# A change to a kernel

A Trainium2 kernel in raw Bass. Each change is traced through the code before it is run; then its result is given, and at the end why.

## The inputs

From the reference program:

~~~python
D_MODEL = 1024
BATCH = 1
SEQ = 128
DEPTH = 1
DEC_BATCH = 1
DEC_SEQ = 512
PAST_LEN = 128
GRID_W = 64
N_HEADS = 8
QK_DIM = 64
V_DIM = 2 * QK_DIM
QK_COLS = N_HEADS * 2 * QK_DIM
V_COLS = N_HEADS * V_DIM
AXIS_DIM = QK_DIM // 2
ROPE_BASE = 10000.0
CONV_W = D_MODEL
CONV_K = 3
N_GROUPS = 4
EXPERTS_PER_GROUP = 4
N_EXPERTS = N_GROUPS * EXPERTS_PER_GROUP
TOP_K = 2
D_EXPERT = 512
Q_BLOCK = 128
IN_COLS = 3 * CONV_W + 2 * QK_COLS + V_COLS + 2 * D_MODEL
EPS = 1e-6
kernel_name = "hybrid_diffusion_conv_diffattn_hmoe_step"
_drawn_inputs = setup_inputs
def setup_inputs(seed: int = 0) -> dict:
    key = jax.random.key(seed)
    ks = jax.random.split(key, 32)
    f32 = jnp.float32
    def nrm(k, shape, scale=1.0):
        return jax.random.normal(k, shape, f32) * scale
    d = D_MODEL
    return {
        "x_prompt": nrm(ks[0], (BATCH, SEQ, d)),
        "x_sample": nrm(ks[1], (DEC_BATCH, DEC_SEQ, d)),
        "cache_k": nrm(ks[2], (DEC_BATCH, DEPTH, PAST_LEN, N_HEADS, 2, QK_DIM)),
        "cache_v": nrm(ks[3], (DEC_BATCH, DEPTH, PAST_LEN, N_HEADS, V_DIM)),
        "c": nrm(ks[4], (DEC_BATCH, d)),
        "c_ctx": nrm(ks[5], (d,)),
        "w_ada": nrm(ks[6], (DEPTH, d, 6 * d), d ** -0.5),
        "b_ada": nrm(ks[7], (DEPTH, 6 * d), 0.02),
        "norm1_g": 1.0 + nrm(ks[8], (DEPTH, d), 0.02),
        "w_in": nrm(ks[9], (DEPTH, d, IN_COLS), d ** -0.5),
        "conv_w": nrm(ks[10], (DEPTH, CONV_K, CONV_W), CONV_K ** -0.5),
        "w_conv_out": nrm(ks[11], (DEPTH, CONV_W, d), CONV_W ** -0.5),
        "q_norm_g": 1.0 + nrm(ks[12], (DEPTH, QK_DIM), 0.02),
        "k_norm_g": 1.0 + nrm(ks[13], (DEPTH, QK_DIM), 0.02),
        "lambda_q1": nrm(ks[14], (DEPTH, QK_DIM), 0.1),
        "lambda_k1": nrm(ks[15], (DEPTH, QK_DIM), 0.1),
        "lambda_q2": nrm(ks[16], (DEPTH, QK_DIM), 0.1),
        "lambda_k2": nrm(ks[17], (DEPTH, QK_DIM), 0.1),
        "subln_g": 1.0 + nrm(ks[18], (DEPTH, V_DIM), 0.02),
        "w_attn_out": nrm(ks[19], (DEPTH, V_COLS, d), V_COLS ** -0.5),
        "w_o": nrm(ks[20], (DEPTH, d, d), d ** -0.5),
        "norm2_g": 1.0 + nrm(ks[21], (DEPTH, d), 0.02),
        "w_grp": nrm(ks[22], (DEPTH, d, N_GROUPS), d ** -0.5),
        "b_grp": nrm(ks[23], (DEPTH, N_GROUPS), 0.01),
        "w_exp": nrm(ks[24], (DEPTH, d, N_EXPERTS), d ** -0.5),
        "b_exp": nrm(ks[25], (DEPTH, N_EXPERTS), 0.01),
        "w1": nrm(ks[26], (DEPTH, N_EXPERTS, d, D_EXPERT), d ** -0.5),
        "w3": nrm(ks[27], (DEPTH, N_EXPERTS, d, D_EXPERT), d ** -0.5),
        "w2": nrm(ks[28], (DEPTH, N_EXPERTS, D_EXPERT, d), D_EXPERT ** -0.5),
    }
def setup_inputs(seed=0):
    import zlib
    import numpy as np
    out = dict(_drawn_inputs(seed))
    spreads = {}
    factors = {'q_norm_g': 6.288,
     'k_norm_g': 2.826,
     'lambda_q1': 8.0,
     'lambda_q2': 4.457,
     'lambda_k2': 3.253,
     'subln_g': 13.319,
     'b_grp': 15.51,
     'b_exp': 14.283,
     'cache_k': 8.0,
     'cache_v': 8.0,
     'norm2_g': 3.943}
    for name, (base, spread) in spreads.items():
        noise = np.random.default_rng([zlib.crc32(name.encode()), seed]).standard_normal(out[name].shape)
        drawn = base * np.exp(spread * noise) if base else spread * noise
        out[name] = __import__('jax').numpy.asarray(drawn.astype(out[name].dtype))
    for name, factor in factors.items():
        out[name] = (out[name] * factor).astype(out[name].dtype)
    return out
~~~

## The kernel

This version passes the check below. Parts that the changes do not touch are left out, as marked.

~~~python
import math
from contextlib import ExitStack
import numpy as np
import concourse.bass as bass
from concourse import mybir
P = 128
D = 1024
N_LAT = 512
N_CTX = 128
T = N_LAT + N_CTX
NT = T // P
CTX = NT - 1
KT = D // P
HEADS = 8
QK = 64
# ... lines 16 to 20 left out
EXPERTS = 16
# ... lines 22 to 24 left out
SLOTS = 128
SLOT_BITS = 7
CHUNKS = T // SLOTS
# ... lines 28 to 32 left out
LANE = 64
LAST_PAIR = 5
ADA_PAIRS = [(0, 2), (1, 3), (4, 5), (6, 7), (8, 9), (10, 11)]
# ... lines 36 to 89 left out
    return sum(item(i) is not None and not is_wide(i) for i in range(n))
def psum_jobs():
    def xT(k):
        return ("xT", k, "dve" if k % 2 == 0 else "act")
    def T(z):
        return [("qkT", z, "act")]
    def products(m, a, *inside):
        jobs = []
# ... lines 98 to 103 left out
    jobs = [xT(1), xT(0), xT(3), ("ada", 0, "act"), ("adaT", 0, "dve"), xT(2), xT(5), xT(4), ("ada", 1, "act"), xT(7), ("adaT", 1, "dve"), xT(6)]
    for g in range(GROUPS):
# ... lines 106 to 123 left out
        jobs += products(3 * g + 2, 0, ("p1", T(z + 3)), ("p7", [("adaT", 4, "dve")] if g == 0 else []), ("p5", T(z + 4)),
                         ("p2", [("kcT", g, "act")]))
    for j in range(2 * NT):
        if j:
# ... lines 128 to 139 stand in the diff
_count = {"dve": 0, "act": 0}
for _j in [INDEX[name] for name in START_EMPTIED] + list(range(len(START_EMPTIED), len(JOBS))):
# ... lines 142 to 144 left out
def job_bank(j):
    if j < INDEX[("qk", 0)]:
        return START_BANK[JOBS[j][:2]]
    if j < INDEX[("wo", 0)]:
        return (j - INDEX[("prod", (3 * (j >= INDEX[("qk", 2 * NT)]) + 2, 0, "p4"))] + 6) % 8
    return 2 * ((j - INDEX[("wo", 0)]) % 4)
def banks_of(j):
# ... lines 152 to 157 stand in the diff
QUADS = COUPLES // 2
WHOLE = COUPLES - 2
TILES = COUPLES + QUADS
TABLE = TILES + EXPERTS * CHUNKS
# ... lines 162 to 175 left out
def down_units():
    unit = {("a", 0): 0, ("b", 0): 1, ("a", 1): 2, ("b", 1): 0}
    for t in range(2, COUPLES):
        first, second = (("b", "a") if t + 1 == COUPLES else ("a", "b"))
# ... lines 180 to 196 left out
def build(nc, io):
    f32, i32, u32 = mybir.dt.float32, mybir.dt.int32, mybir.dt.uint32
    ALU, ACT, AX = mybir.AluOpType, mybir.ActivationFunctionType, mybir.AxisListType.X
    mult, add, sub = ALU.mult, ALU.add, ALU.subtract
    with ExitStack() as ctx:
        def sb(name, cols, dt=f32, rows=P):
            return ctx.enter_context(nc.sbuf_tensor(name, [rows, cols], dt))
        def sem(name):
            return ctx.enter_context(nc.semaphore(name))
        ring = sb("weight_ring", W_SLOTS * CH)
        x_sb = sb("x", NT * D)
        cols = sb("cols", COLS)
        rows = sb("rows", ROWS)
        mod = sb("mod", 96)
        rwts = sb("router_weights", KT * 20)
        ident = sb("ident", P)
        ones = sb("ones", P)
# ... lines 214 to 218 left out
        place = sb("place", 2 * NT, u32)
        column = sb("place_column", 2 * NT, u32)
# ... lines 221 to 227 left out
        ramp = sb("ramp", P, u32)
        idx = sb("slot_tokens", TABLE, u32)
        idx_row = sb("slot_rows", TABLE, u32)
        idx_ctx = sb("slot_rows_ctx", TABLE, u32)
# ... lines 232 to 236 left out
        is_ctx = ropeC[:, 0:TABLE]
        w_slot = ropeC[:, TABLE:2 * TABLE]
# ... lines 239 to 242 left out
        comb = sb("pair_weights", 2 * NT)
        pair_vals = sb("pair_values", 2 * NT)
        meta = sb("expert_counts", 64, i32)
        arena = sb("arena", 10240 + 17408)
        psum = ctx.enter_context(nc.psum_tensor("psum", [P, 4096], f32))
        def psum_at(off):
            return psum[:, off:off + 512]
        Z = 10240
        def at(off, n, rows_=P):
            return arena[0:rows_, off:off + n]
# ... lines 253 to 270 left out
        late_psum, late_T_psum, late_rows_psum = psum_at(1536), psum_at(3072), psum_at(3072)
# ... lines 272 to 281 left out
        gate1 = at(Z + 10240, 2048).rearrange("p (v n) -> p v n", v=2)
        t_wo = at(Z + 16256, 512)
        mod2 = at(0, 4096).rearrange("p (s v n) -> p s v n", s=2, v=2)
        h2 = at(Z + 5120, NT * D).rearrange("p (i n) -> p i n", i=NT)
        x2T = at(Z, KT * T).rearrange("p (i k t) -> p i k t", i=NT, k=KT)
        rw_fold = at(4096, 2 * KT * 20).rearrange("p (v k n) -> p v k n", v=2, k=KT)
        r_part, r_bias = at(4416, 40), at(4456, 40)
        rt = [at(Z + 14336 + 200 * i, 200) for i in range(NT)]
        desc16 = at(Z + 15336, 16)
# ... lines 291 to 293 left out
        masks = at(Z + 15412, 2 * NT * EXPERTS).rearrange("p (i j e) -> p i j e", i=NT, j=2)
        rank = at(Z + 15572, 2 * NT)
# ... lines 296 to 309 stand in the diff
        sg, hh = at(Z + 4096, 512), at(Z + 4608, 512)
# ... lines 311 to 320 left out
        late_slot = [slot[1].rearrange("p (k n) -> p k n", k=KT), slot[3].rearrange("p (k n) -> p k n", k=KT)]
        gu_unit = [unit.rearrange("p (k n) -> p k n", k=KT)
# ... lines 323 to 330 stand in the diff
            return psum_at(2048) if t + 1 < COUPLES else psum_at(1024)
        def col(name):
            return cols[:, COL[name][0]:COL[name][0] + COL[name][1]]
        def row(name):
            return rows[:, ROW[name][0]:ROW[name][0] + ROW[name][1]]
        rows_dram, h2_dram, y_dram = io["rows_scratch"], io["h2_scratch"], io["y_scratch"][0:T + P, :]
# ... lines 337 to 349 left out
        s_job = sem("psum_job_done")
        s_emptied = {"dve": sem("emptied_by_dve"), "act": sem("emptied_by_act")}
# ... lines 352 to 355 left out
        s_late, s_late_rows, s_lateT = sem("late_ada_done"), sem("late_rows_copied"), sem("late_rows_transposed")
        s_late_mod, s_late_packT, s_late_out = sem("late_rowpack_ready"), sem("late_rowpack_transposed"), sem("late_rows_stored")
        s_late_copied, s_late_read = sem("late_rowpackT_copied"), sem("late_sums_read")
# ... lines 359 to 379 left out
        s_x2 = sem("x2_ready")
        s_x2ss, s_x2sum, s_x2sd, s_h2, s_h2out = sem("x2_squares"), sem("x2_sums"), sem("x2_sqrt"), sem("h2_ready"), sem("h2_stored")
        s_rpart = sem("router_bias_parts")
# ... lines 383 to 389 stand in the diff
        s_sg, s_sg_half, s_hh, s_hh_half = sem("silu_done"), sem("half_silu_done"), sem("hidden_ready"), sem("half_hidden_ready")
        s_HT, s_HT_half = sem("hidden_transposed"), sem("half_hidden_transposed")
# ... lines 392 to 399 stand in the diff
        s_ofx, s_ofw, s_ofy, s_ofst = sem("more_tokens_gathered"), sem("more_weights_loaded"), sem("more_rows_put"), sem("more_rows_confirmed")
        s_ofr = sem("more_rows_gathered")
        s_outx = sem("x2_stored")
        block = ctx.enter_context(nc.Block())
        def emptied(eng, j):
            who, count = EMPTIED[j]
            eng.wait_ge(s_emptied[who], count)
        def job_done(eng, kind, n):
            eng.wait_ge(s_job, INDEX[(kind, n)] + 1)
        def job_psum(kind, n):
            bank = 512 * job_bank(INDEX[(kind, n)])
            return psum[:, bank:bank + 512 * len(banks_of(INDEX[(kind, n)]))]
# ... lines 412 to 437 left out
        def _(sp):
# ... lines 439 to 512 left out
            for lane, n in enumerate(ADA_PAIRS[LAST_PAIR]):
                sp.dma_start(late_slot[lane], chunk_src(("ada", n))).then_inc(s_w[LATE_SLOT[lane]], 16)
            def expert_at(r):
                return sp.value_load(meta[0:1, 48 + r:49 + r], min_val=0, max_val=EXPERTS - 1)
            def load_gate_up(part, which, t, e):
                unit = GU_UNIT[(part, which, t)]
                sp.dma_start(gu_unit[unit], up_src(io["w1"] if part == "gate" else io["w3"], e)).then_inc(s_gu[unit], 16)
# ... lines 520 to 522 left out
            for i in range(NT - 1):
                sp.wait_ge(s_x2, 2 * i + 2)
# ... lines 525 to 535 stand in the diff
                if t == 1:
                    sp.wait_ge(s_late, 1)
# ... lines 538 to 543 stand in the diff
                load_gate_up("up", "a", t, a)
                if t:
                    sp.wait_ge(s_up_mm, t)
# ... lines 547 to 553 stand in the diff
                elif t:
                    sp.wait_ge(s_d, 2 * out_main(t - 1) + 2)
                load_down("a", t, a)
                if t == 0:
                    sp.wait_ge(s_h2out, 16 * NT)
# ... lines 559 to 595 left out
        def _(pool):
            steps = [0]
            def link(ins):
                steps[0] += 1
                ins.then_inc(s_pool, 1)
                pool.wait_ge(s_pool, steps[0])
# ... lines 602 to 685 left out
            def take_rows(lat, ctx_, signal, value):
                nc.gpsimd.indirect_dma_start(acc, None, io["y_sample"], bass.IndirectOffsetOnAxis(ap=lat, axis=0),
                                             bounds_check=N_LAT - 1, oob_is_err=False).then_inc(signal, 16)
# ... lines 689 to 692 left out
            def put_rows(lat, ctx_, signal):
                nc.gpsimd.indirect_dma_start(io["y_sample"], bass.IndirectOffsetOnAxis(ap=lat, axis=0), acc, None,
                                             bounds_check=N_LAT - 1, oob_is_err=False).then_inc(signal, 16)
# ... lines 696 to 705 stand in the diff
            def add_rows(n, lo, hi, index):
# ... lines 707 to 710 left out
                nc.gpsimd.indirect_dma_start(y_dram, bass.IndirectOffsetOnAxis(ap=index, axis=0), gated[n % 2][lo:hi, :], None,
                                             bounds_check=T + P - 1, compute_op=add).then_inc(s_put, 16)
# ... lines 713 to 771 left out
        def _(act):
# ... lines 773 to 960 left out
            for j in range(2 * NT):
                i, half = divmod(j, 2)
                act.wait_ge(s_x2, j + 1)
                A(h2[:, i, 512 * half:512 * (half + 1)], x_sb[:, D * i + 512 * half:D * i + 512 * (half + 1)], ACT.Square,
                  accum_out=stat[:, j:j + 1]).then_inc(s_x2ss, 1)
                evict("x2T", j, x2T[:, i, 4 * half:4 * half + 4, :], job_psum("x2T", j)[:, 0:512].rearrange("p (k t) -> p k t", k=4))
                if half:
                    act.wait_ge(s_x2sum, i + 1)
# ... lines 969 to 976 stand in the diff
            def tokens_T(n, half=False):
                act.wait_ge(s_T, n + 1)
                A((xgT_half if half else xgT).rearrange("p k s -> p (k s)"), psum[:, 0:1024], ACT.Copy).then_inc(s_xgT, 1)
# ... lines 980 to 1037 left out
        def _(dve):
            V = nc.vector
            steps = [0]
            def link(ins):
                steps[0] += 1
                ins.then_inc(s_dve, 1)
                dve.wait_ge(s_dve, steps[0])
# ... lines 1045 to 1388 left out
            def residual(j):
                i, n = divmod(j, 2)
                if j:
                    dve.wait_ge(s_x2, j)
                job_done(dve, "wo", j)
                V.tensor_tensor(t_wo, job_psum("wo", j)[:, 0:512], gate1[:, int(i == CTX), 512 * n:512 * (n + 1)],
                                mult).then_inc(s_emptied["dve"], 1)
                emptied(dve, INDEX[("wo", j)])
                xs = x_sb[:, D * i + 512 * n:D * i + 512 * (n + 1)]
# ... lines 1398 to 1407 stand in the diff
                dve.wait_ge(s_m2rows, 64)
                link(V.scalar_tensor_tensor(out=h2[:, i, :], in0=x_sb[:, D * i:D * (i + 1)], scalar=rstd(i),
                                            in1=mod2[:, 0, int(i == CTX), :], op0=mult, op1=mult))
            def h2_shifted(i):
                V.tensor_tensor(h2[:, i, :], h2[:, i, :], mod2[:, 1, int(i == CTX), :], add).then_inc(s_h2, 1)
# ... lines 1413 to 1418 left out
            def choose(i):
# ... lines 1420 to 1425 left out
                V.scalar_tensor_tensor(out=logit, in0=job_psum("route", i)[:, 0:20], scalar=rstd(i), in1=r_bias[:, 20 * v:20 * (v + 1)],
                                       op0=mult, op1=add).then_inc(s_emptied["dve"], 1)
# ... lines 1428 to 1447 left out
                ins.then_inc(s_upto, 1)
# ... lines 1449 to 1451 left out
                dve.wait_ge(s_upto, i + 1)
            def ranks(i):
                job_done(dve, "rank", i)
                work = rt[i][:, 68:100].rearrange("p (j e) -> p j e", j=2)
                V.tensor_tensor(work, tile_masks(i), job_psum("rank", i)[:, 0:16].unsqueeze(1).to_broadcast([P, 2, 16]),
                                mult).then_inc(s_emptied["dve"], 1)
# ... lines 1458 to 1466 stand in the diff
                                     sorted_at.unsqueeze(1).to_broadcast([P, 16, 16]), ALU.is_equal))
                wide = at(Z + 14336, 256).rearrange("p (a b) -> p a b", a=16)
# ... lines 1469 to 1516 stand in the diff
                    if j >= 4:
# ... lines 1518 to 1542 stand in the diff
            link(V.scalar_tensor_tensor(out=whole, in0=e_exp, scalar=1.0, in1=gsum, op0=add, op1=mult))
# ... lines 1544 to 1557 stand in the diff
            link(V.tensor_scalar(room, ramp[:, 0:16], 2.0, 32.0, ALU.is_lt, mult))
            link(V.tensor_tensor(over, over, room, sub))
            link(V.tensor_scalar(room, ramp[:, 0:16], 14.0, 32.0, ALU.is_ge, mult))
# ... lines 1561 to 1570 left out
                a, b_ = b_, a
# ... lines 1572 to 1586 stand in the diff
            def gate_difference():
                dve.wait_ge(s_g2rows, 32)
                link(V.tensor_tensor(gate2[:, 1, :], gate2[:, 1, :], gate2[:, 0, :], sub))
            dve.wait_ge(s_wslot, 1)
            def hidden(t):
# ... lines 1592 to 1595 left out
                V.scalar_tensor_tensor(out=hh, in0=up_psum, scalar=w_slot[:, t:t + 1], in1=sg, op0=mult, op1=mult).then_inc(s_hh, 1)
            def hidden_half(t):
                dve.wait_ge(s_sg_half, t + 1)
                if t >= 2:
                    dve.wait_ge(s_HT_half, t - 1)
                lanes = slice(half_base(t), half_base(t) + LANE)
                tile = COUPLES + t // 2
                V.scalar_tensor_tensor(out=hh_half[lanes, :], in0=half_psum(t)[lanes, :], scalar=w_slot[lanes, tile:tile + 1],
                                       in1=sg_half[lanes, :], op0=mult, op1=mult).then_inc(s_hh_half, 1)
# ... lines 1605 to 1614 left out
            def rows_made(n):
                dve.wait_ge(s_gate, n + 1)
                for half in range(2):
                    dve.wait_ge(s_d, 2 * n + half + 1)
# ... lines 1619 to 1627 stand in the diff
                hidden(t)
                hidden_half(t)
# ... lines 1630 to 1646 left out
            for half in range(2):
                dve.wait_ge(s_d, 2 * n + half + 1)
                part = gated[n % 2][:, 512 * half:512 * (half + 1)]
# ... lines 1650 to 1654 left out
            def more(r, c, k):
# ... lines 1656 to 1663 left out
                for half in range(2):
                    dve.wait_ge(s_d, k * 2 + (2 * TILES + half + 1))
                    part = gated[1][:, 512 * half:512 * (half + 1)]
# ... lines 1667 to 1673 left out
        def _(pe):
            mm, tr = nc.tensor.matmul, nc.tensor.transpose
            def open_job(kind, n):
                for before in FREED_BY[INDEX[(kind, n)]]:
                    emptied(pe, before)
                return job_psum(kind, n)
            pe.wait_ge(s_const, 4)
            pe.wait_ge(s_siluc, 1)
            def ada_part(p, ps, steps, srcs):
                for k in steps:
                    for lane, w in enumerate(srcs):
                        last = mm(ps[LANE * lane:LANE * (lane + 1), 0:512], lanes_c[:, k, :], w[:, k, :], start=(k == 0), stop=(k == KT - 1))
                return last
# ... lines 1687 to 1978 left out
            for q in range(FJOBS):
                feature_job(q)
                if q == 2 * FCHUNK[("at", 0)] + 1:
                    pe.wait_ge(s_rpart, 1)
# ... lines 1983 to 1994 stand in the diff
                i, half = divmod(j, 2)
                ps = open_job("x2T", j)
                pe.wait_ge(s_x2, j + 1)
# ... lines 1998 to 2000 left out
                last.then_inc(s_job, 1)
# ... lines 2002 to 2006 left out
            def route(i):
                ps = open_job("route", i)
                route_part(i, ps, 0)
                route_part(i, ps, 1).then_inc(s_job, 1)
            def rank(i):
                ps = open_job("rank", i)
                pe.wait_ge(s_mask, i + 1)
                last = mm(ps[:, 0:16], tri[:, :], rt[i][:, 32:48], start=True, stop=(i == 0))
# ... lines 2015 to 2024 stand in the diff
                ps = open_job("wo", j)
                wo_part(j, ps, 0)
                if j == 2:
                    pe.wait_ge(s_rbias_read, 1)
                if j:
# ... lines 2030 to 2055 stand in the diff
                    every = xg[b].rearrange("p (q k) -> p k q", k=KT)
                    last = tr(psum[:, P * t:P * (t + 1)], every[:, t, :], ident[:, :])
                last.then_inc(s_T, 1)
            def next_tokens(n):
                if n:
                    pe.wait_ge(s_xgT, n)
                tokens_T(n % XG, s_xg[n % XG], 16 * (n // XG + 1))
            def weight_table():
# ... lines 2064 to 2070 stand in the diff
                unit = GU_UNIT[(part, which, t)]
                pe.wait_ge(s_gu[unit], 16 * gate_up_count(part, which, t) + EARLIER[unit])
# ... lines 2073 to 2146 left out
            def half_down(j):
                n = out_half(j)
                pe.wait_ge(s_hhT_half, 2 * j + 2)
                first, second = down_weights("b", 2 * j), down_weights("b", 2 * j + 1)
                for half in range(2):
                    out, cols_ = down_bank(n, half), slice(512 * half, 512 * (half + 1))
                    for k in range(4):
                        for lane, w in enumerate((first, second)):
# ... lines 2155 to 2173 stand in the diff
            next_tokens(2)
            half_hidden_T(0)
            pe.wait_ge(s_late_copied, 1)
            pe.wait_ge(s_shifted, 1)
# ... lines 2178 to 2229 left out
    grid_w, axis = 64, QK // 2
# ... lines 2231 to 2237 left out
def kernel(**inputs):
# ... lines 2239 to 2241 left out
    flat = {name: x[name][0] for name in ("w_ada", "w_in", "w_conv_out", "w_attn_out", "w_o", "w1", "w3", "w2")}
# ... lines 2243 to 2259 left out
    io = {name: nc.dram_tensor("in_" + name, a.shape, f32, kind="ExternalInput").ap() for name, a in arrays.items()}
    outs = {"y_prompt": (N_CTX, D), "y_sample": (N_LAT, D), "new_k": (P, D), "new_v": (P, D)}
    for name, shape in outs.items():
        io[name] = nc.dram_tensor(name, shape, f32, kind="ExternalOutput").ap()
    for name, shape, dt in (("rows_scratch", (64, P), f32), ("h2_scratch", (T, D), f32), ("y_scratch", (PAIRS_ALL, D), f32),
                            ("table_scratch", (SLOTS, EXPERTS * CHUNKS), u32)):
        io[name] = nc.dram_tensor(name, shape, dt, kind="Internal").ap()
# ... lines 2267 to 2270 left out
~~~

## The check

Each version is built for the chip and then run in the instruction-level simulator with its race detector on. The run must end, and the outputs must be finite and agree with the reference within bounds. A version can fail by a data race, a semaphore race, a deadlock, NaN or inf, wrong values, a read of memory that it has not written, or a refusal by the build. The simulator fills memory that was never written with NaN and refuses most reads of bytes that still belong to an earlier tile. The race detector takes semaphore waits and drains, with what follows from them, as order. Queue order serves between TensorE's matmuls and transposes, except in the row-tile case below; on another engine it does not order a compute instruction's write after an earlier compute instruction's read, whatever the distance. It also counts as data races, when nothing orders them, two engines on one PSUM bank and 32-partition quadrant, reads included; two matmuls from different row tiles of one tiling mode into one bank and quadrant; and two Pool instructions in which different Q7 cores both read or both write the same 16 partitions, the cores being counted from each operand's start partition. A wait on an engine's compute instruction covers its earlier compute instructions. Most reads of SBUF or PSUM bytes last written under another tensor's name are refused, padding included.

## Change 1, to the kernel above

~~~diff
--- before.py
+++ after.py
@@ -128,12 +128,13 @@
             jobs.append(("x2T", j - 1, "act"))
         if j >= 4 and j % 2 == 0:
             jobs.append(("rank", (j - 4) // 2, "dve"))
+        if j == 2 * NT - 1:
+            jobs.append(("rank", NT - 2, "dve"))
         jobs.append(("wo", j, "dve"))
         if j >= 2 and j % 2 == 0:
             jobs.append(("route", (j - 2) // 2, "dve"))
     last = NT - 1
-    jobs += [("rank", last - 1, "dve"), ("x2T", 2 * last + 1, "act"), ("route", last, "dve"), ("rank", last, "dve")]
-    return jobs + [("count", 0, "dve")]
+    return jobs + [("x2T", 2 * last + 1, "act"), ("route", last, "dve"), ("rank", last, "dve")]
 JOBS = psum_jobs()
 INDEX = {(kind, n): j for j, (kind, n, _) in enumerate(JOBS)}
 EMPTIED = [None] * len(JOBS)
@@ -152,6 +153,7 @@
     return {job_bank(j), job_bank(j) + 1} if JOBS[j][0] == "xT" else {job_bank(j)}
 FREED_BY = [sorted({max(i for i in range(j) if bank in banks_of(i)) for bank in banks_of(j) if any(bank in banks_of(i) for i in range(j))})
             for j in range(len(JOBS))]
+RULES = 5
 PAIRS = 4
 EMPTY = 1024
 COUPLES = EXPERTS // 2
@@ -296,14 +298,18 @@
         counts, over, scan, scan2 = at(Z + 15680, 16), at(Z + 15696, 16), at(Z + 15712, 32), at(Z + 15744, 32)
         key, sorted_at, room = at(Z + 16768, 16), at(Z + 16784, 16), at(Z + 16800, 16)
         square = at(Z + 16816, 256).rearrange("p (a b) -> p a b", a=16)
-        looked = at(Z + 17072, 2 * NT * EXPERTS).rearrange("p (i e) -> p i e", i=2 * NT)
-        ten = [at(Z + 17232 + 10 * n, 2 * NT) for n in range(17)]
+        rules = at(Z + 17072, RULES * EXPERTS).rearrange("p (v e) -> p v e", v=RULES)
+        found = at(Z + 17152, RULES * 2 * NT).rearrange("p (v n) -> p v n", v=RULES)
+        part16 = [at(Z + 17232 + 16 * n, EXPERTS) for n in range(10)]
+        looked = at(Z, RULES * 2 * NT * EXPERTS).rearrange("p (v n e) -> p v n e", v=RULES, n=2 * NT)
+        ten = [at(Z + 1024 + 10 * n, 2 * NT) for n in range(5)]
         hots = sb("slot_one_hots", (NT - 2) * 2 * SLOTS)
         first_p, second_u, third_u = at(9728, 256), at(9984, 256), hots[:, 512:768]
         lanes_c = hots[:, 0:KT * LANE].rearrange("p (k l) -> p k l", l=LANE)
         hot_homes = [hots[:, 512:768], ropeS[:, 0:256], ropeS[:, 256:512], ropeC[:, 256:512], at(Z + 3584, 2 * SLOTS)]
         slot_hot = [home.rearrange("p (j s) -> p j s", j=2) for home in hot_homes]
-        pair_hot = [at(Z + 15776 + 2 * TABLE * b, 2 * TABLE).rearrange("p (j e) -> p j e", j=2) for b in range(2)]
+        wide_hot = [at(Z + 15776 + 4 * TABLE * b, 4 * TABLE).rearrange("p (j e) -> p j e", j=2) for b in range(2)]
+        pair_hot = [at(Z + 16512 + 2 * TILES * i, 2 * TILES).rearrange("p (j e) -> p j e", j=2) for i in range(NT)]
         xg = [at(1024 * b, 1024) for b in range(XG)]
         xgT_half = at(3072, 1024).rearrange("p (k s) -> p k s", k=KT)
         xgT = at(4096, 1024).rearrange("p (k s) -> p k s", k=KT)
@@ -323,8 +329,9 @@
                    for unit in (slot[2], slot[0], at(5120, CH), x_sb[:, 0:CH], slot[1], slot[3])]
         down_unit = [unit.rearrange("p (k n) -> p k n", k=4) for unit in (at(Z + 10240, CH), at(Z + 5120, CH), at(Z, CH))]
         pair = [psum[:, 1024 * j:1024 * (j + 1)] for j in range(PAIRS)]
-        table_psum = pair[PAIRS - 1][:, 512:512 + TABLE]
-        weight_psum = pair[PAIRS - 2][:, 512:512 + TABLE]
+        table_psum = psum[:, 3584:3584 + TILES]
+        wide_psum = psum[:, 2560:2560 + 2 * TABLE]
+        count_psum = [psum[:, 2816 + 16 * n:2832 + 16 * n] for n in range(2)]
         shifted_psum = psum[:, 3840:3904]
         gate_psum, up_psum, hiddenT_psum = psum_at(1024), psum_at(1536), psum_at(2560)
         def half_psum(t):
@@ -383,7 +390,7 @@
         s_last_rstd, s_last_scaled, s_last_wide = sem("last_tile_rstd"), sem("last_tile_scaled"), sem("last_tile_times_scale")
         s_rexp_in, s_rexp, s_mask, s_hot = sem("route_exp_in"), sem("route_exp"), sem("masks_ready"), sem("one_hots_ready")
         s_ramp, s_table, s_meta = sem("ramp_made"), sem("table_summed"), sem("meta_ready")
-        s_upto, s_order, s_slot = sem("counts_of_tiles_ready"), sem("expert_order_ready"), sem("slot_tokens_ready")
+        s_upto, s_count, s_order, s_slot = sem("counts_of_tiles_ready"), sem("tokens_counted"), sem("expert_order_ready"), sem("slot_tokens_ready")
         s_xg = [sem(f"tokens_gathered{b}") for b in range(XG)]
         s_T, s_xgT = sem("xg_transposed"), sem("xgT_copied")
         s_gate_mm, s_up_mm, s_half_mm = sem("gate_done"), sem("up_done"), sem("half_gate_up_done")
@@ -392,8 +399,8 @@
         s_hhT, s_hhT_half, s_d = sem("hiddenT_copied"), sem("half_hiddenT_copied"), sem("down_done")
         s_gate, s_prod = sem("slot_gates_ready"), sem("y_gated")
         s_whot, s_wtable, s_wslot = sem("weight_rows_ready"), sem("weights_summed"), sem("slot_weights_ready")
-        s_rows_of, s_rows_f, s_shift, s_shifted = (sem(n) for n in (
-            "slot_rows_ready", "slot_rows_out_ready", "slot_rows_shifted", "shifted_rows_ready"))
+        s_rows_f, s_shift, s_shifted = (sem(n) for n in (
+            "slot_rows_out_ready", "slot_rows_shifted", "shifted_rows_ready"))
         s_put, s_whole, s_acc, s_y, s_yput = (sem(n) for n in ("rows_added", "y_copied", "rows_gathered", "y_ready", "y_put"))
         s_gu = [s_w[2], s_w[0], sem("gate_up_loaded2"), sem("gate_up_loaded3"), s_w[1], s_w[3]]
         s_dw = [sem(f"down_loaded{u}") for u in range(3)]
@@ -525,11 +532,6 @@
                 sp.dma_start(y_dram[P * i:P * (i + 1), :], x_sb[:, D * i:D * (i + 1)]).then_inc(s_outx, 16)
                 sp.wait_ge(s_h2, i + 1)
                 sp.dma_start(h2_dram[P * i:P * (i + 1), :], h2[:, i, :]).then_inc(s_h2out, 16)
-            job_done(sp, "wo", 2 * NT - 1)
-            sp.wait_ge(s_h2, NT)
-            sp.dma_start(h2_dram[P * CTX:P * NT, :], h2[:, CTX, :]).then_inc(s_h2out, 16)
-            sp.dma_start(y_dram[P * CTX:P * NT, :], x_sb[:, D * CTX:D * NT]).then_inc(s_outx, 16)
-            sp.dma_start(y_dram[T:T + P, :], x_sb[:, D * CTX:D * NT]).then_inc(s_outx, 16)
             sp.wait_ge(s_order, 1)
             for t in range(COUPLES - 1):
                 a, b = expert_at(COUPLES - 1 - t), expert_at(COUPLES + t)
@@ -538,6 +540,8 @@
                 if t >= 2:
                     sp.wait_ge(s_half_mm, t - 1)
                 load_gate_up("gate", "a", t, a)
+                if t == 0:
+                    job_done(sp, "wo", 2 * NT - 1)
                 load_gate_up("gate", "b", t, b)
                 if t:
                     sp.wait_ge(s_gate_mm, t)
@@ -547,7 +551,11 @@
                 else:
                     sp.wait_ge(s_outx, 16 * NT + 16)
                 load_gate_up("up", "b", t, b)
-                if t == 1:
+                if t == 0:
+                    sp.wait_ge(s_xg[0], 16)
+                    sp.wait_ge(s_x2, 2 * NT)
+                    sp.wait_ge(s_last_scaled, 1)
+                elif t == 1:
                     sp.wait_ge(s_wtable, NT)
                 elif t % 2:
                     sp.wait_ge(s_d, 2 * out_half(t // 2 - 1) + 2)
@@ -696,10 +704,10 @@
                 nc.gpsimd.indirect_dma_start(io["y_prompt"], bass.IndirectOffsetOnAxis(ap=ctx_, axis=0), acc, None,
                                              bounds_check=N_CTX - 1, oob_is_err=False).then_inc(signal, 16)
             pool.wait_ge(s_m2rows, 64)
-            pool.wait_ge(s_x2, 2 * NT)
-            nc.gpsimd.tensor_tensor(gate1[:, 0, :], x_sb[:, D * CTX:D * NT], mod2[:, 0, 1, :], mult).then_inc(s_last_wide, 1)
-            pool.wait_ge(s_last_scaled, 1)
-            nc.gpsimd.tensor_tensor(h2[:, CTX, :], h2[:, CTX, :], mod2[:, 1, 1, :], add).then_inc(s_h2, 1)
+            for half in range(2):
+                pool.wait_ge(s_x2, 2 * CTX + half + 1)
+                part = slice(512 * half, 512 * (half + 1))
+                nc.gpsimd.tensor_tensor(gate1[:, 0, part], x_sb[:, D * CTX:D * NT][:, part], mod2[:, 0, 1, part], mult).then_inc(s_last_wide, 1)
             pool.wait_ge(s_slot, 1)
             pool.wait_ge(s_h2out, 16 * NT)
             added = [0]
@@ -969,8 +977,13 @@
                     A(stat[:, 3 * NT + i:3 * NT + i + 1], stat[:, 2 * NT + i:2 * NT + i + 1], ACT.Sqrt, bias=eps[:, :],
                       scale=1.0 / D).then_inc(s_x2sd, 1)
             act.wait_ge(s_last_rstd, 1)
-            act.wait_ge(s_last_wide, 1)
+            act.wait_ge(s_last_wide, 2)
             A(h2[:, CTX, :], gate1[:, 0, :], ACT.Copy, scale=stat[:, 5 * NT - 1:5 * NT]).then_inc(s_last_scaled, 1)
+            act.wait_ge(s_x2, 2 * NT)
+            act.dma_start(y_dram[P * CTX:P * NT, :], x_sb[:, D * CTX:D * NT]).then_inc(s_outx, 16)
+            act.dma_start(y_dram[T:T + P, :], x_sb[:, D * CTX:D * NT]).then_inc(s_outx, 16)
+            act.wait_ge(s_h2, NT)
+            act.dma_start(h2_dram[P * CTX:P * NT, :], h2[:, CTX, :]).then_inc(s_h2out, 16)
             act.wait_ge(s_rexp_in, 1)
             A(g_exp, g_less, ACT.Exp)
             A(e_exp, e_less, ACT.Exp).then_inc(s_rexp, 1)
@@ -1398,10 +1411,11 @@
                 V.tensor_tensor(xs, xs, t_wo, add).then_inc(s_x2, 1)
             def rstd(i):
                 return stat[:, 4 * NT + i:4 * NT + i + 1]
-            def x2_rstd(i):
+            def x2_sum(i):
                 dve.wait_ge(s_x2ss, 2 * i + 2)
                 V.tensor_tensor(stat[:, 2 * NT + i:2 * NT + i + 1], stat[:, 2 * i:2 * i + 1], stat[:, 2 * i + 1:2 * i + 2],
                                 add).then_inc(s_x2sum, 1)
+            def x2_rstd(i):
                 dve.wait_ge(s_x2sd, i + 1)
                 link(V.reciprocal(rstd(i), stat[:, 3 * NT + i:3 * NT + i + 1]))
             def h2_scaled(i):
@@ -1458,9 +1472,8 @@
                 emptied(dve, INDEX[("rank", i)])
                 link(V.reduce_sum(rank[:, 2 * i:2 * i + 2], work, axis=AX))
             def expert_order():
-                job_done(dve, "count", 0)
-                V.tensor_copy(counts, job_psum("count", 0)[:, 0:16])
-                link(V.scalar_tensor_tensor(out=key, in0=job_psum("count", 0)[:, 0:16], scalar=float(P), in1=desc16, op0=mult, op1=add))
+                dve.wait_ge(s_count, 1)
+                link(V.scalar_tensor_tensor(out=key, in0=count_psum[0], scalar=float(P), in1=desc16, op0=mult, op1=add))
                 link(V.tensor_tensor(square, key.unsqueeze(1).to_broadcast([P, 16, 16]), key.unsqueeze(2).to_broadcast([P, 16, 16]), ALU.is_gt))
                 link(V.reduce_sum(sorted_at, square, axis=AX))
                 link(V.tensor_tensor(square, ramp[:, 0:16].unsqueeze(2).to_broadcast([P, 16, 16]),
@@ -1469,48 +1482,65 @@
                 link(V.tensor_tensor(wide, square, ramp[:, 0:16].unsqueeze(1).to_broadcast([P, 16, 16]), mult))
                 link(V.reduce_sum(room, wide, axis=AX))
                 V.tensor_copy(meta[:, 48:64], room).then_inc(s_order, 1)
-                dve.sem_inc(s_emptied["dve"], 1)
+            def rank_distance():
+                second, near, far, big = part16[0:4]
+                V.tensor_scalar(second, sorted_at, 7.5, None, ALU.is_ge)
+                link(V.tensor_scalar(near, sorted_at, -1.0, 7.5, mult, add))
+                link(V.scalar_tensor_tensor(out=far, in0=sorted_at, scalar=7.5, in1=near, op0=sub, op1=ALU.max))
+                link(V.tensor_scalar(big, far, 6.5, 32.0, ALU.is_ge, mult))
+            def place_rules():
+                second, near, far, big, start, cap, step, whole_, past, twice = part16
+                V.tensor_scalar(start, far, 128.0, -64.0, mult, add)
+                V.tensor_scalar(rules[:, 1], big, -1.0, 32.0, mult, add)
+                V.scalar_tensor_tensor(out=step, in0=far, scalar=-64.0, in1=big, op0=mult, op1=add)
+                V.tensor_scalar(whole_, big, 96.0, None, add)
+                V.tensor_scalar(past, sorted_at, float(CHUNKS * SLOTS), float(TILES * SLOTS), mult, add)
+                link(V.tensor_tensor(twice, big, second, mult))
+                V.scalar_tensor_tensor(out=rules[:, 0], in0=second, scalar=96.0, in1=start, op0=mult, op1=add)
+                V.scalar_tensor_tensor(out=rules[:, 2], in0=step, scalar=928.0, in1=second, op0=add, op1=mult)
+                link(V.scalar_tensor_tensor(out=rules[:, 3], in0=twice, scalar=-2.0, in1=whole_, op0=mult, op1=add))
+                link(V.tensor_tensor(past, past, rules[:, 3], sub))
+                link(V.tensor_tensor(past, past, rules[:, 0], sub))
+                link(V.tensor_tensor(rules[:, 4], past, rules[:, 2], sub))
+            def rules_found():
+                flat = masks.rearrange("p i j e -> p (i j) e")
+                shape = [P, RULES, 2 * NT, EXPERTS]
+                link(V.tensor_tensor(looked, flat.unsqueeze(1).to_broadcast(shape), rules.unsqueeze(2).to_broadcast(shape), mult))
+                link(V.reduce_sum(found.rearrange("p v n -> p (v n)"), looked.rearrange("p v n e -> p (v n) e"), axis=AX))
             def places():
-                flat = masks.rearrange("p i j e -> p (i j) e")
-                at_, far, big, second, start, over_by, beyond = ten[0:7]
-                link(V.tensor_tensor(looked, flat, sorted_at.unsqueeze(1).to_broadcast([P, 2 * NT, 16]), mult))
-                link(V.reduce_sum(at_, looked, axis=AX))
-                V.tensor_scalar(ten[7], at_, 7.5, None, ALU.is_ge)
-                link(V.tensor_scalar(ten[8], at_, -1.0, 7.5, mult, add))
-                link(V.scalar_tensor_tensor(out=far, in0=at_, scalar=7.5, in1=ten[8], op0=sub, op1=ALU.max))
-                link(V.tensor_scalar(big, far, 6.5, 32.0, ALU.is_ge, mult))
-                V.tensor_scalar(start, far, 128.0, -64.0, mult, add)
-                V.scalar_tensor_tensor(out=ten[8], in0=far, scalar=-64.0, in1=big, op0=mult, op1=add)
-                V.tensor_tensor(over_by, rank, big, sub)
-                link(V.tensor_tensor(ten[9], rank, big, add))
-                link(V.scalar_tensor_tensor(out=second, in0=ten[9], scalar=32.0, in1=ten[7], op0=ALU.is_ge, op1=mult))
-                V.scalar_tensor_tensor(out=ten[10], in0=ten[8], scalar=928.0, in1=second, op0=add, op1=mult)
-                V.scalar_tensor_tensor(out=ten[11], in0=ten[7], scalar=96.0, in1=start, op0=mult, op1=add)
-                link(V.scalar_tensor_tensor(out=ten[12], in0=big, scalar=2.0, in1=ten[7], op0=mult, op1=mult))
-                V.tensor_tensor(ten[13], ten[10], ten[11], add)
-                link(V.tensor_tensor(over_by, over_by, ten[12], add))
-                V.tensor_scalar(beyond, over_by, 96.0, None, ALU.is_ge)
-                V.scalar_tensor_tensor(out=ten[14], in0=at_, scalar=float(CHUNKS * SLOTS), in1=over_by, op0=mult, op1=add)
-                link(V.tensor_tensor(ten[13], ten[13], rank, add))
-                link(V.scalar_tensor_tensor(out=ten[14], in0=ten[14], scalar=float(TILES * SLOTS - 96), in1=ten[13], op0=add, op1=sub))
-                link(V.tensor_tensor(ten[14], ten[14], beyond, mult))
-                link(V.tensor_tensor(ten[13], ten[13], ten[14], add))
-                link(V.tensor_copy(place[:, :], ten[13]))
+                passed, full, at_ = ten[0:3]
+                V.tensor_tensor(passed, rank, found[:, 1], ALU.is_ge)
+                V.tensor_tensor(full, rank, found[:, 3], ALU.is_ge)
+                link(V.tensor_tensor(at_, rank, found[:, 0], add))
+                V.tensor_tensor(passed, passed, found[:, 2], mult)
+                link(V.tensor_tensor(full, full, found[:, 4], mult))
+                link(V.tensor_tensor(at_, at_, passed, add))
+                link(V.tensor_tensor(at_, at_, full, add))
+                link(V.tensor_copy(place[:, :], at_))
                 link(V.tensor_scalar(column[:, :], place[:, :], SLOT_BITS, None, ALU.logical_shift_right))
-                V.tensor_scalar(ten[15], column[:, :], 1.0, None, mult)
-                link(V.scalar_tensor_tensor(out=ten[16], in0=column[:, :], scalar=-float(SLOTS), in1=ten[13], op0=mult, op1=add))
+                V.tensor_scalar(ten[3], column[:, :], 1.0, None, mult)
+                link(V.scalar_tensor_tensor(out=ten[4], in0=column[:, :], scalar=-float(SLOTS), in1=at_, op0=mult, op1=add))
             def one_hots(i):
-                if i >= 2:
-                    dve.wait_ge(s_table, i - 1)
                 for j in range(2):
                     n = 2 * i + j
-                    V.tensor_scalar(slot_hot[i][:, j, :], ramp[:, 0:SLOTS], ten[16][:, n:n + 1], None, ALU.is_equal)
-                    last = V.tensor_scalar(pair_hot[i % 2][:, j, :], ramp[:, 0:TABLE], ten[15][:, n:n + 1],
+                    V.tensor_scalar(slot_hot[i][:, j, :], ramp[:, 0:SLOTS], ten[4][:, n:n + 1], None, ALU.is_equal)
+                    last = V.tensor_scalar(pair_hot[i][:, j, :], ramp[:, 0:TILES], ten[3][:, n:n + 1],
                                            pair_vals[:, NT * j + i:NT * j + i + 1], ALU.is_equal, mult)
                 last.then_inc(s_hot, 1)
+            def wide_hots(i):
+                if i >= 2:
+                    dve.wait_ge(s_wtable, i - 1)
+                for j in range(2):
+                    n = 2 * i + j
+                    V.tensor_scalar(wide_hot[i % 2][:, j, 0:TABLE], ramp[:, 0:TABLE], ten[3][:, n:n + 1],
+                                    comb[:, NT * j + i:NT * j + i + 1], ALU.is_equal, mult)
+                    last = V.tensor_scalar(wide_hot[i % 2][:, j, TABLE:2 * TABLE], ramp[:, 0:TABLE], ten[3][:, n:n + 1],
+                                           pair_vals[:, NT * j + i:NT * j + i + 1], ALU.is_equal, mult)
+                last.then_inc(s_whot, 1)
             for j in range(1, 2 * NT):
                 residual(j - 1)
                 if j % 2 == 0:
+                    x2_sum(j // 2 - 1)
                     x2_rstd(j // 2 - 1)
                     h2_scaled(j // 2 - 1)
                     h2_shifted(j // 2 - 1)
@@ -1518,25 +1548,41 @@
                         ranks(j // 2 - 2)
                 elif j >= 3:
                     choose((j - 3) // 2)
+            ranks(NT - 2)
+            expert_order()
             residual(2 * NT - 1)
-            ranks(NT - 2)
+            rank_distance()
+            x2_sum(NT - 1)
+            place_rules()
             x2_rstd(NT - 1)
             dve.sem_inc(s_last_rstd, 1)
             choose(NT - 1)
+            dve.wait_ge(s_last_scaled, 1)
+            h2_shifted(NT - 1)
+            rules_found()
             ranks(NT - 1)
-            expert_order()
             places()
             for i in range(NT):
                 one_hots(i)
             dve.wait_ge(s_table, NT)
-            link(V.tensor_scalar(idx_row[:, :], table_psum, float(EMPTY), None, add))
-            V.tensor_scalar(idx[:, :], idx_row[:, :], EMPTY - 1, None, ALU.bitwise_and).then_inc(s_slot, 1)
-            V.tensor_scalar(idx_ctx[:, :], idx_row[:, :], N_LAT, None, ALU.bitwise_xor)
+            link(V.tensor_scalar(idx_row[:, 0:TILES], table_psum, float(EMPTY), None, add))
+            V.tensor_scalar(idx[:, 0:TILES], idx_row[:, 0:TILES], EMPTY - 1, None, ALU.bitwise_and).then_inc(s_slot, 1)
+            V.tensor_scalar(idx_ctx[:, 0:TILES], idx_row[:, 0:TILES], N_LAT, None, ALU.bitwise_xor)
             dve.wait_ge(s_slot, 1)
-            V.tensor_scalar(is_ctx[:, :], idx[:, :], float(N_LAT), None, ALU.is_ge).then_inc(s_rows_of, 1)
+            V.tensor_scalar(is_ctx[:, 0:TILES], idx[:, 0:TILES], float(N_LAT), None, ALU.is_ge)
             link(V.tensor_scalar(spare_row[:, :], col("tokid")[:, 0:1], float(T), None, add))
             link(V.tensor_scalar(rows_out[:, :], idx_row[:, 0:TILES], spare_row[:, 0:1], None, ALU.min))
             V.tensor_copy(idx_out[:, :], rows_out[:, :]).then_inc(s_rows_f, 1)
+            dve.wait_ge(s_lateT, 1)
+            late = late_T_psum.rearrange("p (t l v) -> p l t v", t=4, v=2)
+            for lane, n in enumerate(ADA_PAIRS[LAST_PAIR]):
+                last = V.tensor_tensor(mod[:, 8 * n:8 * n + 8].rearrange("p (n v) -> p n v", v=2), late[:, LANE // 2 * lane],
+                                       col("b_ada")[:, 4 * n:4 * n + 4].unsqueeze(2).to_broadcast([P, 4, 2]), add)
+            last.then_inc(s_late_read, 1)
+            dve.wait_ge(s_late_read, 1)
+            V.tensor_copy(rp[:, 3], m6[:, 5]).then_inc(s_late_mod, 1)
+            dve.wait_ge(s_count, 2)
+            V.tensor_copy(counts, count_psum[1])
             dve.wait_ge(s_rexp, 1)
             gsum, whole = sums[:, 0:NT], sums[:, NT:2 * NT]
             link(V.reduce_sum(gsum, g_exp.rearrange("p (i n) -> p i n", i=NT), axis=AX))
@@ -1544,14 +1590,13 @@
             link(V.reciprocal(comb[:, 0:NT], whole))
             link(V.tensor_tensor(comb[:, NT:2 * NT], comb[:, 0:NT], e_exp, mult))
             for i in range(NT):
-                if i >= 2:
-                    dve.wait_ge(s_wtable, i - 1)
-                for j in range(2):
-                    last = V.tensor_scalar(pair_hot[i % 2][:, j, :], ramp[:, 0:TABLE], ten[15][:, 2 * i + j:2 * i + j + 1],
-                                           comb[:, NT * j + i:NT * j + i + 1], ALU.is_equal, mult)
-                last.then_inc(s_whot, 1)
+                wide_hots(i)
             dve.wait_ge(s_wtable, NT)
-            V.tensor_copy(w_slot, weight_psum).then_inc(s_wslot, 1)
+            link(V.tensor_scalar(idx_row[:, TILES:TABLE], wide_psum[:, TABLE + TILES:2 * TABLE], float(EMPTY), None, add))
+            V.tensor_copy(w_slot, wide_psum[:, 0:TABLE]).then_inc(s_wslot, 1)
+            V.tensor_scalar(idx_ctx[:, TILES:TABLE], idx_row[:, TILES:TABLE], N_LAT, None, ALU.bitwise_xor)
+            link(V.tensor_scalar(idx[:, TILES:TABLE], idx_row[:, TILES:TABLE], EMPTY - 1, None, ALU.bitwise_and))
+            V.tensor_scalar(is_ctx[:, TILES:TABLE], idx[:, TILES:TABLE], float(N_LAT), None, ALU.is_ge)
             by_order = at(Z + 14336, 256).rearrange("p (a b) -> p a b", a=16)
             link(V.tensor_tensor(by_order, square, counts.unsqueeze(1).to_broadcast([P, 16, 16]), mult))
             link(V.reduce_sum(over, by_order, axis=AX))
@@ -1572,15 +1617,6 @@
             link(V.tensor_copy(meta[:, 0:16], over))
             link(V.tensor_copy(meta[:, 16:32], a[:, 15:31]))
             V.tensor_copy(meta[:, 32:33], a[:, 31:32]).then_inc(s_meta, 1)
-            dve.wait_ge(s_lateT, 1)
-            late = late_T_psum.rearrange("p (t l v) -> p l t v", t=4, v=2)
-            for lane, n in enumerate(ADA_PAIRS[LAST_PAIR]):
-                last = V.tensor_tensor(mod[:, 8 * n:8 * n + 8].rearrange("p (n v) -> p n v", v=2), late[:, LANE // 2 * lane],
-                                       col("b_ada")[:, 4 * n:4 * n + 4].unsqueeze(2).to_broadcast([P, 4, 2]), add)
-            last.then_inc(s_late_read, 1)
-            dve.wait_ge(s_late_read, 1)
-            V.tensor_copy(rp[:, 3], m6[:, 5]).then_inc(s_late_mod, 1)
-            dve.wait_ge(s_rows_of, 1)
             dve.wait_ge(s_shift, 1)
             V.tensor_copy(idx_b[0:32, :], shifted_psum[0:32, 0:WHOLE])
             V.tensor_copy(idx_q[0:LANE, :], shifted_psum[0:LANE, 32:32 + QUADS]).then_inc(s_shifted, 1)
@@ -1619,9 +1655,9 @@
                     part = gated[n % 2][:, 512 * half:512 * (half + 1)]
                     V.tensor_tensor(part, psum[:, 3072 + 512 * half:3584 + 512 * half], part, mult).then_inc(s_prod, 1)
             hidden(0)
+            hidden_half(0)
             gate_difference()
             slot_gates(0, 0)
-            hidden_half(0)
             rows_made(0)
             slot_gates(1, 1)
             for t in range(1, COUPLES - 1):
@@ -1983,12 +2019,12 @@
                     mm(psum[:, 3072:3112], ones[:, :], r_part, start=True, stop=True).then_inc(s_rbias, 1)
             last_job = FJOBS - 1
             pe.wait_ge(s_fev, 6 * last_job + 4)
-            def wo_part(j, ps, part):
+            def wo_part(j, ps, part, steps=range(4)):
                 i, n = divmod(j, 2)
                 w = o_slot[n]
                 pe.wait_ge(s_w[O_SLOT[n]], 32)
                 pe.wait_ge(s_mixT, 2 + 2 * part)
-                for k in range(4 * part, 4 * part + 4):
+                for k in (4 * part + step for step in steps):
                     last = mm(ps[:, 0:512], mixT[:, k, P * i:P * (i + 1)], w[:, k, :], start=(k == 0), stop=(k == KT - 1))
                 return last
             def x2_T(j):
@@ -2015,10 +2051,13 @@
                 if i:
                     last = mm(ps[:, 0:16], ones[:, :], rt[i - 1][:, 48:64], start=False, stop=True)
                 last.then_inc(s_job, 1)
+            def count(tiles):
+                pe.wait_ge(s_upto, tiles)
+                mm(count_psum[tiles - NT + 1], ones[:, :], rt[tiles - 1][:, 48:64], start=True, stop=True).then_inc(s_count, 1)
             def table(i):
                 pe.wait_ge(s_hot, i + 1)
                 for j in range(2):
-                    last = mm(table_psum, slot_hot[i][:, j, :], pair_hot[i % 2][:, j, :], start=(i == 0 and j == 0),
+                    last = mm(table_psum, slot_hot[i][:, j, :], pair_hot[i][:, j, :], start=(i == 0 and j == 0),
                               stop=(i == NT - 1 and j == 1))
                 last.then_inc(s_table, 1)
             for j in range(2 * NT):
@@ -2030,26 +2069,28 @@
                     x2_T(j - 1)
                 if j >= 4 and j % 2 == 0:
                     rank((j - 4) // 2)
-                wo_part(j, ps, 1).then_inc(s_job, 1)
+                if j == 2 * NT - 1:
+                    wo_part(j, ps, 1, range(1))
+                    rank(NT - 2)
+                    count(NT - 1)
+                    wo_part(j, ps, 1, range(1, 4)).then_inc(s_job, 1)
+                else:
+                    wo_part(j, ps, 1).then_inc(s_job, 1)
                 if j >= 2 and j % 2 == 0:
                     route((j - 2) // 2)
-            rank(NT - 2)
             ps = open_job("route", NT - 1)
             route_part(NT - 1, ps, 0)
             x2_T(2 * NT - 1)
             route_part(NT - 1, ps, 1).then_inc(s_job, 1)
             pe.wait_ge(s_w[LATE_SLOT[0]], 32)
             pe.wait_ge(s_w[LATE_SLOT[1]], 32)
-            ada_part(LAST_PAIR, late_psum, range(0, 4), late_slot)
+            ada_part(LAST_PAIR, late_psum, range(0, 2), late_slot)
             rank(NT - 1)
-            ps = open_job("count", 0)
-            pe.wait_ge(s_upto, NT)
-            mm(ps[:, 0:16], ones[:, :], rt[NT - 1][:, 48:64], start=True, stop=True).then_inc(s_job, 1)
-            ada_part(LAST_PAIR, late_psum, range(4, 8), late_slot).then_inc(s_late, 1)
+            count(NT)
+            ada_part(LAST_PAIR, late_psum, range(2, 8), late_slot).then_inc(s_late, 1)
             for i in range(NT):
                 table(i)
             emptied(pe, INDEX[("rank", NT - 1)])
-            emptied(pe, INDEX[("count", 0)])
             def tokens_T(b, gathered, value):
                 pe.wait_ge(gathered, value)
                 for t in range(KT):
@@ -2064,7 +2105,7 @@
                 for i in range(NT):
                     pe.wait_ge(s_whot, i + 1)
                     for j in range(2):
-                        last = mm(weight_psum, slot_hot[i][:, j, :], pair_hot[i % 2][:, j, :], start=(i == 0 and j == 0),
+                        last = mm(wide_psum, slot_hot[i][:, j, :], wide_hot[i % 2][:, j, :], start=(i == 0 and j == 0),
                                   stop=(i == NT - 1 and j == 1))
                     last.then_inc(s_wtable, 1)
             def weights(part, which, t):
@@ -2155,19 +2196,20 @@
                             rows_ = slice(LANE * lane, LANE * (lane + 1))
                             last = mm(out[rows_, :], hhT_half[:, k, rows_], w[:, k, cols_], start=(k == 0), stop=(k == 3))
                     last.then_inc(s_d, 1)
-            weight_table()
-            next_tokens(0)
             pe.wait_ge(s_late_rows, 1)
             for t in range(4):
                 last = tr(late_T_psum[:, P * t:P * (t + 1)], late_rows[:, P * t:P * (t + 1)], ident[:, :])
             last.then_inc(s_lateT, 1)
-            next_tokens(1)
+            next_tokens(0)
             main_gate(0)
+            pe.wait_ge(s_order, 1)
+            weight_table()
             pe.wait_ge(s_late_mod, 1)
             tr(late_rows_psum[0:16, 0:P], rowpack[:, 48:64], ident[:, :]).then_inc(s_late_packT, 1)
             pe.wait_ge(s_rows_f, 1)
             mm(shifted_psum[0:32, 0:WHOLE], ident[:, 96:P], rows_out[:, 0:WHOLE], start=True, stop=True)
             mm(shifted_psum[0:LANE, 32:32 + QUADS], ident[:, LANE:P], rows_out[:, COUPLES:TILES], start=True, stop=True).then_inc(s_shift, 1)
+            next_tokens(1)
             main_up(0)
             half_gate_up(0)
             hidden_T(0)
~~~

### Trace

1. Hunks in diff order.
   - Jobs: rank 3 moves before wo 9; job "count" is dropped.
   - Constant RULES = 5.
   - Arena: rules, found, part16, looked, ten, wide_hot, pair_hot.
   - PSUM: table_psum in bank 7; wide_psum and count_psum in bank 5.
   - Semaphores: s_count added, s_rows_of dropped, s_last_wide now counts to 2.
   - SP: CTX stores leave; the wo 9 wait moves behind gate a; new waits precede down a.
   - Pool: product in two halves; the add moves to DVE.
   - ACT: takes the CTX stores.
   - DVE: x2_sum split off; expert_order early; rules; one-hots split; late ada moved; overflow tables later; hidden_half(0) moved.
   - PE: wo 9 split, count(4), count(5), late transposes before tokens, weight_table after main_gate(0).

2. Job indices, counted from wo 0: wo 8 = 22, route 3 = 23, x2T 8 = 24, rank 3 = 25, wo 9 = 26, x2T 9 = 27, route 4 = 28, rank 4 = 29. Banks `2 * (n % 4)`: 24 in 0, 25 in 2, 26 in 4, 27 in 6, 28 in 0, 29 in 2. PE completes x2T 8, rank 3, wo 9, x2T 9, route 4, rank 4, which is the s_job order. DVE empties rank 2, wo 8, route 3, rank 3, wo 9, route 4, rank 4, which is the list order. The old extra `dve.sem_inc(s_emptied["dve"], 1)` left with its job. The counts agree.

3. Does the early count deadlock? count(4) needs s_upto 4 from choose(3), which needs route 3, issued at PE's j = 8. wo 9 opens on wo 8, emptied by residual(8). x2T 8 needs s_x2 9, also residual(8). DVE reaches ranks(3) and expert_order after choose(3) without needing wo 9. No cycle.

4. Bank 5. count_psum[0] is columns 2816..2831, count_psum[1] 2832..2847, wide_psum 2560..2743. count(5) waits s_upto 5, incremented by choose(4) after the linked key read of count_psum[0]. weight_table waits s_whot, which follows `V.tensor_copy(counts, count_psum[1])`. The Trainium skill says a starting matmul clears bits over the whole bank, not data. No accumulation is open in bank 5 at either count, so both survive. Earlier readers of bank 5: open_job for x2T 8 waits for ACT's emptying of x2T 7, and s_upto covers DVE. Closed by those waits.

5. Other banks. wo 9's group stays open in bank 4 while rank 3 and count(4) write banks 2 and 5. late_psum is bank 3, beside rank 4 in bank 2. DVE reads bank 7 before s_rows_f, and PE writes shifted_psum after it. main_gate(0) writes bank 2 after `emptied(pe, INDEX[("rank", NT - 1)])`. late_T in bank 6 follows s_late_rows, and late_rows_psum follows s_late_mod. No collision there.

6. Arena, offsets from Z. wide_hot: 2 × 368 words, 15776..16511. pair_hot: 5 × 24, 16512..16631. key starts at 16768. rules 17072..17151, found 17152..17201, part16 17232..17391, end 17408. looked 0..799 and ten 1024..1073 lie on x2T tiles 0 and 1. choose(4) waited for route 4, so PE has read those. t_wo spans 16256..16767 under the hot areas; residual(9) finished before the later links. Whether a left-out name owns 16144..16255 is not visible.

7. `wide` at 14336..14591 covers rt[0] and rt[1][0:56] and is now written before choose(4). rank(2) was the last reader of rt[1][48:64]; ranks(2) waited for it. count(4) reads rt[3] and choose(4) builds on later tiles. Safe.

8. Values. Old place: rank + ten11 + ten10, plus ten14 when beyond. rule0 = 96·second + start. rule1 = 32 − big is the passing threshold. rule3 = 96 + big − 2·big·second. rule4 = 640·at + 1536 − rule3 − rule0 − rule2. A rank past rule3 gives 640·at + 1536 + rank − rule3, as before. For a second expert with big = 32 the thresholds are 0 and 64; with big = 0, 32 and 96: a full rank has always passed, so subtracting rule2 is right. Expert order now comes from four tiles, yet capacity depends on position alone and `over` uses the full counts. Only overflow volume can change.

9. rules_found: [P,5,10,16] operands have three free dimensions with broadcasts, 800 products into 50 sums. The shapes are legal. Unlinked writes in place_rules precede a link, whose wait covers earlier ones.

10. CTX tile. Pool writes gate1[:,0,0:512] at s_x2 9; row 0 was last read by residual(7). ACT waits s_last_wide 2 and s_last_rstd. DVE adds after s_last_scaled, making s_h2 5; ACT then stores. Totals: s_h2out 64 + 16 = 80, s_outx 64 + 32 = 96, the values waited for. ACT blocks on s_h2 while DVE needs only s_last_scaled: no cycle. xg gathers overwrite mod2 only after s_h2out 80.

11. SP loads. s_order no longer implies wo 9 done. Gate a at t = 0 is issued on s_order alone; count(4) stands after wo 8 but inside wo 9, so its unit must not be O_SLOT[1]. GU_UNIT and O_SLOT are left out; the placed `job_done(sp, "wo", 2 * NT - 1)` before gate b fits units slot[2] and slot[0]. Up a follows that wait. Up b follows s_outx 96. Down a overwrites 10240..14335, including gate1; s_x2 10 and s_last_scaled close both readers. Down a at t = 1 overwrites ten and slot_hot[4]; s_wtable 5 closes that.

12. Split tables. pair_hot has one buffer per tile, so dropping the s_table wait leaves no reuse. wide_hot alternates two, guarded by s_wtable i − 1. idx columns 12..91 are now written after s_slot. DVE's s_meta increment follows them; Pool's overflow wait is left out, and it needs the counts in meta anyway. is_ctx is followed by links before slot_gates.

13. PE tail. PE now waits s_late_rows before next_tokens(0). Would ACT copy late rows only after tokens_T(0)? Its main body is left out. s_late comes before the tables, so a copy ahead of the first tokens is natural, but this is unproved. DVE's s_lateT wait then follows, with s_slot already given. weight_table needs s_whot, and DVE needs nothing later from PE. hidden_half(0) ahead of gate_difference waits on s_sg_half; no printed line makes that depend on slot gates.

14. No printed line fails. The riskiest new access is the early SP load on s_order, closed for everything but gate a by the moved job_done; then the s_late_rows order and the unseen owner of 16144..16255. The forecast is a pass, with deadlock or a data race in unseen lines as the residue.

Verdict before the run: it passes the check (chance of passing: 72 in 100).

### Result

The version passed the check. It also gave the right result on a Trainium2 chip.

## Why change 1 passed

A near version failed with a data race:

~~~text
PsumBankConflict: PSUM bank conflict (core 0): PE WRITE(psum) and the earlier DVE READ(psum) both use PSUM bank 5, partitions 0-31, and nothing orders them: the earlier instruction is DVE instruction #971 and engine PE is only synchronized with DVE instructions through #966.
Prior Instruction I-4394 : DVE TensorCopy wait:S[tokens_counted]>=2 out=[dt.float32@arena_set+25920:[[27648, 128], [1, 16]]] in=[dt.float32@psum_set+2832:[[4096, 128], [1, 16]]] 
[cut]
~~~

From that version to this one:

~~~diff
--- before.py
+++ after.py
@@ -1582,4 +1582,6 @@
             dve.wait_ge(s_late_read, 1)
             V.tensor_copy(rp[:, 3], m6[:, 5]).then_inc(s_late_mod, 1)
+            dve.wait_ge(s_count, 2)
+            V.tensor_copy(counts, count_psum[1])
             dve.wait_ge(s_rexp, 1)
             gsum, whole = sums[:, 0:NT], sums[:, NT:2 * NT]
@@ -1590,6 +1592,4 @@
             for i in range(NT):
                 wide_hots(i)
-            dve.wait_ge(s_count, 2)
-            V.tensor_copy(counts, count_psum[1])
             dve.wait_ge(s_wtable, NT)
             link(V.tensor_scalar(idx_row[:, TILES:TABLE], wide_psum[:, TABLE + TILES:2 * TABLE], float(EMPTY), None, add))
~~~

Bank 5 is the tight place. `count_psum[1]` (columns 2832 to 2847) shares it with `wide_psum` (2560 to 2743), and `weight_table` writes the latter as soon as `pe.wait_ge(s_whot, i + 1)` lets it.

With `s_whot` alone to hold PE, a copy that does not wait for `s_wtable` must therefore be finished before DVE raises `s_whot` for tile 0. In this version the copy stands ahead of `wide_hots(i)`, so each `s_whot` increment covers it: under the check, a wait on an engine's compute instruction covers its earlier compute instructions. `dve.wait_ge(s_count, 2)` orders the copy after the count matmul.

The near version had the copy after the loop. PE could then start its matmuls into bank 5 with only `s_whot` to hold it. The message names that read, at psum+2832, as instruction #971, with PE synchronized only through #966. Each `wide_hots` issues four instructions, so #966 is likely tile 3's last and the PE write tile 3's matmul. Disjoint columns do not help.

The deciding rule is in the message and in the Trainium skill's page on PSUM: two engines on one bank and 32-partition quadrant collide, reads included. The near version's behaviour on a chip: not run.

The trace in hindsight. The forecast was right. Step 4 decided it: `weight_table` waits `s_whot`, "which follows `V.tensor_copy(counts, count_psum[1])`", exactly the order that the near version lacked. Recounted: TABLE is 92, so `wide_psum` ends at 2743; the job indices 22 to 29, the arena ranges and the totals 80 and 96 hold. 

Step 14 ranked the early SP load as riskiest, while the near run shows the bank 5 read to be fragile.

Steps 6, 11 and 13 left doubts on left-out lines: the owner of 16144 to 16255, `GU_UNIT` against `O_SLOT`, and ACT's late-row copy. Step 7's remark on what `choose(4)` reads also rested on unprinted lines. The simulator pass settles these for the checked schedule.

To carry over. When a result is moved into a PSUM bank that a later accumulation also uses, check that its reader is ordered against the matmuls of that accumulation, as here by being issued before the compute instruction whose increment releases the first of them; disjoint columns give no protection.
